# A change to a kernel

A Trainium2 kernel in Tile. Each change is traced through the code before it is run; then its result is given, and at the end why.

## The inputs

From the reference program:

~~~python
D_MODEL = 2048
BATCH = 1
SEQ = 256
DEPTH = 1
MEM_LEN = 256
CHUNK = 64
RET_HEADS = 4
RET_DK = 256
RET_DV = 256
GLA_HEADS = 4
GLA_DK = 128
GLA_DV = 256
GLA_LOWRANK = 16
GLA_TAU = 16.0
MIX_WIDTH = RET_HEADS * RET_DV + GLA_HEADS * GLA_DV
ROPE_BASE = 10000.0
MEM_HEADS = 4
MEM_HEAD_DIM = D_MODEL // MEM_HEADS
N_GROUPS = 4
EXPERTS_PER_GROUP = 8
N_EXPERTS = N_GROUPS * EXPERTS_PER_GROUP
EXPERT_FF = 512
FINE_TOP_K = 2
MOE_BLOCK = 128
LN_EPS = 1e-5
DEEPNORM_ALPHA = (2 * DEPTH) ** 0.25
DEEPNORM_BETA = (8 * DEPTH) ** -0.25
IN_SIZES = (RET_HEADS * RET_DK, RET_HEADS * RET_DK, RET_HEADS * RET_DV, RET_HEADS * RET_DV,
            GLA_HEADS * GLA_DK, GLA_HEADS * GLA_DK, GLA_HEADS * GLA_DV, GLA_HEADS * GLA_DV,
            GLA_LOWRANK)
IN_WIDTH = sum(IN_SIZES)
kernel_name = "hymba_retnet_gla_hmoe_deepnorm"
_drawn_inputs = setup_inputs
def setup_inputs(seed: int = 0) -> dict:
    key = jax.random.key(seed)
    ks = jax.random.split(key, 26)
    nrm = jax.random.normal
    L, D = DEPTH, D_MODEL
    offset = jax.random.randint(ks[2], (BATCH, 1), 0, 1024, dtype=jnp.int32)
    positions = offset + jnp.arange(SEQ, dtype=jnp.int32)[None, :]
    return {
        "x": nrm(ks[0], (BATCH, SEQ, D), jnp.float32),
        "mem": nrm(ks[1], (BATCH, MEM_LEN, D), jnp.float32),
        "positions": positions,
        "w_in": nrm(ks[3], (L, D, IN_WIDTH)) * D ** -0.5,
        "w_gla_a2": nrm(ks[4], (L, GLA_LOWRANK, GLA_HEADS * GLA_DK)) * GLA_LOWRANK ** -0.5,
        "b_gla_a": 0.1 * nrm(ks[5], (L, GLA_HEADS * GLA_DK)),
        "g_gla_norm": 1.0 + 0.02 * nrm(ks[6], (L, GLA_DV)),
        "w_mix_out": nrm(ks[7], (L, MIX_WIDTH, D)) * MIX_WIDTH ** -0.5 * DEEPNORM_BETA,
        "ln1_g": 1.0 + 0.02 * nrm(ks[8], (L, D)),
        "ln1_b": 0.02 * nrm(ks[9], (L, D)),
        "w_mq": nrm(ks[10], (L, D, D)) * D ** -0.5,
        "w_mk": nrm(ks[11], (L, D, D)) * D ** -0.5,
        "w_mv": nrm(ks[12], (L, D, D)) * D ** -0.5,
        "w_mo": nrm(ks[13], (L, D, D)) * D ** -0.5 * DEEPNORM_BETA,
        "ln2_g": 1.0 + 0.02 * nrm(ks[14], (L, D)),
        "ln2_b": 0.02 * nrm(ks[15], (L, D)),
        "w_route_group": nrm(ks[16], (L, D, N_GROUPS)) * D ** -0.5,
        "b_route_group": 0.01 * nrm(ks[17], (L, N_GROUPS)),
        "w_route_expert": nrm(ks[18], (L, D, N_EXPERTS)) * D ** -0.5,
        "b_route_expert": 0.01 * nrm(ks[19], (L, N_GROUPS, EXPERTS_PER_GROUP)),
        "w_exp_gate": nrm(ks[20], (L, N_EXPERTS, D, EXPERT_FF)) * D ** -0.5,
        "w_exp_up": nrm(ks[21], (L, N_EXPERTS, D, EXPERT_FF)) * D ** -0.5,
        "w_exp_down": nrm(ks[22], (L, N_EXPERTS, EXPERT_FF, D)) * EXPERT_FF ** -0.5 * DEEPNORM_BETA,
        "ln3_g": 1.0 + 0.02 * nrm(ks[23], (L, D)),
        "ln3_b": 0.02 * nrm(ks[24], (L, D)),
    }
def setup_inputs(seed=0):
    import zlib
    import numpy as np
    out = dict(_drawn_inputs(seed))
    spreads = {}
    factors = {'b_gla_a': 4.42,
     'g_gla_norm': 8.0,
     'b_route_group': 26.7,
     'b_route_expert': 13.577,
     'ln3_g': 8.314,
     'ln3_b': 8.186}
    for name, (base, spread) in spreads.items():
        noise = np.random.default_rng([zlib.crc32(name.encode()), seed]).standard_normal(out[name].shape)
        drawn = base * np.exp(spread * noise) if base else spread * noise
        out[name] = __import__('jax').numpy.asarray(drawn.astype(out[name].dtype))
    for name, factor in factors.items():
        out[name] = (out[name] * factor).astype(out[name].dtype)
    return out
~~~

## The kernel

This version passes the check below.

~~~python
import math
from contextlib import ExitStack
import numpy as np
import concourse.bass as bass
import concourse.tile as tile
from concourse import mybir
from concourse._compat import with_exitstack
F32 = mybir.dt.float32
F32R = mybir.dt.float32r
I32 = mybir.dt.int32
AF = mybir.ActivationFunctionType
OP = mybir.AluOpType
AX = mybir.AxisListType
PSUM = bass.MemoryType.PSUM
D = 2048
T = 256
EPS = 1e-5
ALPHA = 2.0 ** 0.25
NE = 32
FF = 512
CAP = 32
NU = 19
def bcast_rows(ap1d, n, off=0, parts=128):
    return bass.AP(tensor=ap1d.tensor, offset=ap1d.offset + off, ap=[[0, parts], [1, n]])
@with_exitstack
def layer(ctx: ExitStack, tc: tile.TileContext, a, out, dbg=None):
    nc = tc.nc
    pe, act, dve, pool, sp = nc.tensor, nc.scalar, nc.vector, nc.gpsimd, nc.sync
    cp = ctx.enter_context(tc.tile_pool(name="cp", bufs=1))
    up = ctx.enter_context(tc.tile_pool(name="up", bufs=NU))
    sm = ctx.enter_context(tc.tile_pool(name="sm", bufs=2))
    ps = ctx.enter_context(tc.tile_pool(name="ps", bufs=4, space=PSUM))
    ctx.enter_context(tc.manual_schedule())
    if dbg is None:
        dbg = lambda *_: None
    def unit(shape, dt=F32, name="u"):
        return up.tile(shape, dt, name=name, tag="u")
    def s1(name, shape=(128, T), dt=F32):
        return sm.tile(list(shape), dt, name=name, tag="s1", bufs=6)
    def s2(name, shape=(128, 2, T), dt=F32):
        return sm.tile(list(shape), dt, name=name, tag="s2", bufs=10)
    def acc_ps(shape=(128, 512)):
        return ps.tile(list(shape), F32, name="acc", tag="acc")
    def aux_ps(shape):
        return ps.tile(list(shape), F32, name="aux", tag="aux")
    mm = pe.matmul
    x2 = a["x"][0]
    mem2 = a["mem"][0]
    w_in = a["w_in"][0]
    w_mix, w_mq, w_mk, w_mv, w_mo = (a[n][0] for n in ("w_mix_out", "w_mq", "w_mk", "w_mv", "w_mo"))
    pieces, raws, splits = [], {}, {}
    state = dict(loaded=0, split=0, ahead=2)
    def dense_piece(w, c0, nk, ncol, k0):
        ap = w.rearrange("(k p) f -> p k f", p=128)[:, k0:k0 + nk, c0:c0 + ncol]
        def load():
            t = unit([128, nk, ncol], name="wr")
            sp.dma_start(out=t, in_=ap)
            return t
        pieces.append((load, nk, ncol))
        return len(pieces) - 1
    def ensure_load(n):
        while state["loaded"] < min(n, len(pieces)):
            i = state["loaded"]
            raws[i] = pieces[i][0]()
            state["loaded"] += 1
    def ensure_split(n):
        while state["split"] < min(n, state["ndense"]):
            i = state["split"]
            ensure_load(i + 1)
            _, nk, ncol = pieces[i]
            hi = unit([128, nk, ncol], F32R, name="wh")
            lo = unit([128, nk, ncol], F32R, name="wl")
            act.activation(hi, raws[i], AF.Copy)
            dve.tensor_tensor(lo, raws[i], hi.bitcast(F32), op=OP.subtract)
            splits[i] = (hi, lo)
            del raws[i]
            state["split"] += 1
    def get_split(i):
        ensure_split(i + 2)
        ensure_load(i + 2 + state["ahead"])
        return splits.pop(i)
    bgq = []
    flags = set()
    def need(f):
        while f not in flags:
            yield False
    def step():
        for g in list(bgq):
            try:
                if next(g) is not False:
                    return True
            except StopIteration:
                bgq.remove(g)
                return True
        return False
    def drain(gens=None):
        if gens is None:
            while bgq:
                assert step(), "background stuck"
        else:
            for g in gens:
                for r in g:
                    assert r is not False
    def l1_block(ids, xT, evac, nbg=2):
        accs = [acc_ps() for _ in range(2)]
        for q, i in enumerate(ids):
            hi, lo = get_split(i)
            for kc in range(4):
                xt = xT[q][:, kc]
                for t in range(2):
                    xh, xl = xt[:, 0, t * 128:(t + 1) * 128], xt[:, 1, t * 128:(t + 1) * 128]
                    mm(accs[t], xh, hi[:, kc], start=(q == 0 and kc == 0), stop=False)
                    mm(accs[t], xh, lo[:, kc], start=False, stop=False)
                    mm(accs[t], xl, hi[:, kc], start=False, stop=(q == 3 and kc == 3))
            for _ in range(nbg):
                step()
        evac(accs)
    def l2_block(ids, xT, evac, nbg=2):
        accs = [acc_ps() for _ in range(2)]
        for q, i in enumerate(ids):
            hi, lo = get_split(i)
            for kc in range(8):
                K = q * 8 + kc
                xt = xT[K // 4][:, K % 4]
                for f in range(2):
                    wh, wl = hi[:, kc, f * 128:(f + 1) * 128], lo[:, kc, f * 128:(f + 1) * 128]
                    if K < 15:
                        mm(accs[f].rearrange("p (a b) -> p a b", a=2), wh, xt, start=(K == 0), stop=False)
                        mm(accs[f][:, :T], wl, xt[:, 0], start=False, stop=False)
                    else:
                        mm(accs[f][:, :T], wl, xt[:, 0], start=False, stop=False)
                        mm(accs[f].rearrange("p (a b) -> p a b", a=2), wh, xt, start=False, stop=True)
            for _ in range(nbg):
                step()
        evac(accs)
    def l2_sum(dst, acc, scale=None):
        t = s1("l2t")
        if scale is None:
            act.activation(t, acc[:, T:], AF.Copy)
            dve.tensor_tensor(dst, acc[:, :T], t, op=OP.add)
        else:
            act.activation(t, acc[:, T:], AF.Copy, scale=scale)
            dve.scalar_tensor_tensor(dst, acc[:, :T], scale, t, op0=OP.mult, op1=OP.add)
    def l1_ids(w, c0):
        return [dense_piece(w, c0, 4, 512, 4 * q) for q in range(4)]
    def l2_ids(w, c0):
        return [dense_piece(w, c0, 8, 256, 8 * q) for q in range(2)]
    ident = cp.tile([128, 128], F32, name="ident")
    ij = cp.tile([128, T], F32, name="ij")
    pool.iota(ij, pattern=[[1, T]], base=0, channel_multiplier=-1, allow_small_or_imprecise_dtypes=True)
    dve.tensor_scalar(ident, ij[:, :128], 0.0, None, op0=OP.is_equal)
    xtok = [unit([128, D], name=f"xtok{t}") for t in range(2)]
    for t in range(2):
        for c in range(2):
            sp.dma_start(out=xtok[t][:, c * 1024:(c + 1) * 1024],
                         in_=x2[t * 128:(t + 1) * 128, c * 1024:(c + 1) * 1024])
    eps_t = cp.tile([128, 1], F32, name="eps_t")
    pool.memset(eps_t, EPS)
    ones = cp.tile([128, 128], F32, name="ones")
    pool.memset(ones, 1.0)
    RQ, RK, RV, RG, GQ, GK, GV, GG, GL = 0, 1024, 2048, 3072, 4096, 4608, 5120, 6144, 7168
    ids = {}
    for h in range(2):
        ids["gq", h] = l2_ids(w_in, GQ + 256 * h)
        ids["gk", h] = l2_ids(w_in, GK + 256 * h)
    for b in range(2):
        ids["gv", b] = l1_ids(w_in, GV + 512 * b)
    for b in range(2):
        ids["rv", b] = l1_ids(w_in, RV + 512 * b)
    for h in range(4):
        ids["rk", h] = l2_ids(w_in, RK + 256 * h)
        ids["rq", h] = l2_ids(w_in, RQ + 256 * h)
    for b in range(2):
        ids["rg", b] = l1_ids(w_in, RG + 512 * b)
    for b in range(2):
        ids["gg", b] = l1_ids(w_in, GG + 512 * b)
    NK1 = 3
    for b in range(NK1):
        ids["mk", b] = l2_ids(w_mk, 256 * b)
    for b in range(4):
        ids["mix", b] = l1_ids(w_mix, 512 * b)
    for b in range(NK1, 8):
        ids["mk", b] = l2_ids(w_mk, 256 * b)
    for b in range(4):
        ids["mv", b] = l1_ids(w_mv, 512 * b)
    for b in range(8):
        ids["mq", b] = l2_ids(w_mq, 256 * b)
    for b in range(4):
        ids["mo", b] = l1_ids(w_mo, 512 * b)
    state["ndense"] = len(pieces)
    def make_T(src, dst, affine=None, eng_alt=False):
        for q in range(8):
            p = aux_ps([128, 2, T])
            for k in range(2):
                kc = 2 * q + k
                for t in range(2):
                    pe.transpose(p[:, k, t * 128:(t + 1) * 128], src[t][:, kc * 128:(kc + 1) * 128], ident)
            d = dst[q // 2][:, (q % 2) * 2:(q % 2) * 2 + 2]
            if affine is None:
                act.activation(d[:, :, 0], p, AF.Copy)
                dve.tensor_tensor(d[:, :, 1], p, d[:, :, 0].bitcast(F32), op=OP.subtract)
            else:
                g, b = affine
                f = s2("fT")
                for k in range(2):
                    kc = 2 * q + k
                    dve.tensor_scalar(f[:, k], p[:, k], g[:, kc:kc + 1], b[:, kc:kc + 1], op0=OP.mult, op1=OP.add)
                act.activation(d[:, :, 0], f, AF.Copy)
                dve.tensor_tensor(d[:, :, 1], f, d[:, :, 0].bitcast(F32), op=OP.subtract)
            yield True
    def split_T(name):
        return [unit([128, 4, 2, T], F32R, name=f"{name}{i}") for i in range(4)]
    xT = split_T("xT")
    gen = make_T(xtok, xT)
    ensure_load(3)
    for _ in gen:
        pass
    ensure_split(2)
    pos_i = cp.tile([128, T], I32, name="pos_i")
    pool.dma_start(pos_i, bcast_rows(a["positions"][0], T))
    invf = cp.tile([128, 1], F32, name="invf")
    pool.dma_start(invf, a["inv_freq"])
    wgl = cp.tile([128, 16, 16], F32, name="wgl")
    pool.dma_start(wgl, w_in.rearrange("(k p) f -> p k f", p=128)[:, :, GL:GL + 16])
    wa2 = cp.tile([17, 512], F32, name="wa2")
    pool.dma_start(wa2[:16], a["w_gla_a2"][0])
    pool.dma_start(wa2[16:17], a["b_gla_a"])
    gnb = cp.tile([128, 256], F32, name="gnb")
    pool.dma_start(gnb, bcast_rows(a["g_gla_norm"][0], 256))
    lnr = cp.tile([32, 128], F32, name="lnr")
    pool.dma_start(lnr[0:16], a["ln1_g"].rearrange("l (k p) -> (l k) p", p=128))
    pool.dma_start(lnr[16:32], a["ln1_b"].rearrange("l (k p) -> (l k) p", p=128))
    ln2g = cp.tile([128, 16], F32, name="ln2g")
    pool.dma_start(ln2g, a["ln2_g"].rearrange("l (p k) -> (l p) k", k=16))
    ln2b = cp.tile([128, 16], F32, name="ln2b")
    pool.dma_start(ln2b, a["ln2_b"].rearrange("l (p k) -> (l p) k", k=16))
    wr = cp.tile([128, 16, 36], F32, name="wr")
    pool.dma_start(wr[:, :, 0:4], a["w_route_group"][0].rearrange("(p k) f -> p k f", k=16))
    pool.dma_start(wr[:, :, 4:36], a["w_route_expert"][0].rearrange("(p k) f -> p k f", k=16))
    br = cp.tile([128, 36], F32, name="br")
    pool.dma_start(br[:, 0:4], bcast_rows(a["b_route_group"][0], 4))
    pool.dma_start(br[:, 4:36], bcast_rows(a["b_route_expert"][0].rearrange("g e -> (g e)"), 32))
    glh = cp.tile([128, 16, 16], F32R, name="glh")
    gll = cp.tile([128, 16, 16], F32R, name="gll")
    act.activation(glh, wgl, AF.Copy)
    dve.tensor_tensor(gll, wgl, glh.bitcast(F32), op=OP.subtract)
    causal = cp.tile([128, T], F32, name="causal")
    ymask = cp.tile([128, 8, 128], mybir.dt.uint8, name="ymask")
    sincos = cp.tile([128, 2, T], F32, name="sincos")
    Dm = cp.tile([128, 4, 384], F32, name="Dm")
    def bg_consts():
        dve.tensor_scalar(causal, ij, 0.0, None, op0=OP.is_ge)
        ii = s1("ii", (128, 2, 128), I32)
        pool.iota(ii[:, 0], pattern=[[1, 128]], base=0, channel_multiplier=0)
        pool.iota(ii[:, 1], pattern=[[0, 128]], base=0, channel_multiplier=1)
        xo = s1("xo", (128, 128), I32)
        dve.tensor_tensor(xo, ii[:, 0], ii[:, 1], op=OP.bitwise_xor)
        xf = s1("xf", (128, 128))
        dve.tensor_copy(xf, xo)
        dve.tensor_tensor(xf, xf, causal[:, :128], op=OP.mult)
        dve.tensor_copy(ymask[:, 0], causal[:, :128])
        for l in range(7):
            dve.tensor_scalar(ymask[:, 1 + l], xf, float(2 ** l), None, op0=OP.is_ge)
        yield True
        ang = s1("ang")
        nn = s1("nn")
        dve.tensor_copy(ang, pos_i)
        dve.tensor_scalar(ang, ang, invf, None, op0=OP.mult)
        MAGIC = 12582912.0
        dve.tensor_scalar(nn, ang, float(np.float32(1.0 / (2 * math.pi))), MAGIC, op0=OP.mult, op1=OP.add)
        dve.tensor_scalar(nn, nn, MAGIC, None, op0=OP.subtract)
        c1 = 6.28125
        r = 2 * math.pi - c1
        c2 = float(np.float32(math.floor(r * 2 ** 21) / 2 ** 21))
        c3 = float(np.float32(r - c2))
        for c in (c1, c2, c3):
            dve.scalar_tensor_tensor(ang, nn, -c, ang, op0=OP.mult, op1=OP.add)
        yield True
        PI = 3.1415925
        cc = s1("cc")
        dve.tensor_scalar(cc, ang, math.pi / 2, None, op0=OP.add)
        dve.tensor_scalar(nn, cc, math.pi, -2 * math.pi, op0=OP.is_gt, op1=OP.mult)
        dve.tensor_tensor(cc, cc, nn, op=OP.add)
        dve.tensor_scalar(cc, cc, PI, -PI, op0=OP.min, op1=OP.max)
        dve.tensor_scalar(ang, ang, PI, -PI, op0=OP.min, op1=OP.max)
        act.activation(sincos[:, 0], cc, AF.Sin)
        act.activation(sincos[:, 1], ang, AF.Sin)
        yield True
        rel = s1("rel")
        dve.tensor_scalar(rel, ij, 0.0, None, op0=OP.max)
        for h in range(4):
            lg = float(np.log1p(-np.exp2(np.float32(-5.0 - h))).astype(np.float32))
            e = s1("dexp")
            act.activation(e, rel, AF.Exp, scale=lg)
            dve.scalar_tensor_tensor(Dm[:, h, :T], e, 0.0625, causal, op0=OP.mult, op1=OP.mult)
            dve.tensor_copy(Dm[:, h, T:], Dm[:, h, :128])
            if h % 2:
                yield True
        flags.add("consts")
        yield True
    gqk = unit([128, 2, 4, T], name="gqk")
    vt = [unit([128, D], name=f"vt{t}") for t in range(2)]
    mixed = [unit([128, D], name=f"mixed{t}") for t in range(2)]
    rstat = cp.tile([128, 2, 4, 2], F32, name="rstat")
    gss = cp.tile([128, 2, 4], F32, name="gss")
    rrs = cp.tile([128, 2, 8], F32, name="rrs")
    def bg_gla():
        yield from need("glr")
        yield from need("consts")
        pg = aux_ps([128, 2, 16])
        for t in range(2):
            for kc in range(16):
                xt = xT[kc // 4][:, kc % 4]
                xh, xl = xt[:, 0, t * 128:(t + 1) * 128], xt[:, 1, t * 128:(t + 1) * 128]
                mm(pg[:, t], xh, glh[:, kc], start=(kc == 0), stop=False)
                mm(pg[:, t], xh, gll[:, kc], start=False, stop=False)
                mm(pg[:, t], xl, glh[:, kc], start=False, stop=(kc == 15))
        glr = sm.tile([128, 2, 16], F32, name="glr", bufs=1)
        act.activation(glr, pg, AF.Copy)
        yield True
        pt = aux_ps([16, T])
        for t in range(2):
            pe.transpose(pt[:, t * 128:(t + 1) * 128], glr[:, t], ident)
        glrT = cp.tile([32, T], F32, name="glrT")
        pool.memset(glrT, 1.0)
        act.activation(glrT[:16], pt, AF.Copy)
        yield True
        lx = unit([128, 2, 2, 512], name="lx")
        la, ex = lx[:, 0], lx[:, 1]
        for t in range(2):
            pz = aux_ps([128, 512])
            mm(pz, glrT[:17, t * 128:(t + 1) * 128], wa2, start=True, stop=True)
            dve.tensor_scalar(la[:, t], pz, 0.0, None, op0=OP.min)
            act.activation(ex[:, t], pz, AF.Abs)
        yield True
        act.activation(ex, ex, AF.Exp, scale=-1.0)
        act.activation(ex, ex, AF.Ln, bias=1.0)
        dve.tensor_tensor(la, la, ex, op=OP.subtract)
        yield True
        gbE = unit([128, 2, 4, T], name="gbE")
        gb, E = gbE[:, 0], gbE[:, 1]
        for hp in range(2):
            pb = aux_ps([128, 2, T])
            for k in range(2):
                h = 2 * hp + k
                mm(pb[:, k], la[:, 0, h * 128:(h + 1) * 128], causal, start=True, stop=False)
                mm(pb[:, k, 128:], la[:, 1, h * 128:(h + 1) * 128], causal[:, :128], start=False, stop=True)
            act.activation(gb[:, 2 * hp:2 * hp + 2], pb, AF.Copy)
        yield True
        yield from need("gqk")
        dbg("gb", gb)
        gq, gk = gqk[:, 0], gqk[:, 1]
        Sa = unit([128, 3, 4, 128], name="Sa")
        S = [Sa[:, c] for c in range(3)]
        QK = [unit([128, 2, 4, T], name=f"QK{i}") for i in range(2)]
        QL = [t[:, 0] for t in QK]
        KL = [t[:, 1] for t in QK]
        levels = [1, 2, 4, 8, 16, 32, 64]
        def scores(qs, ks, mi):
            for c in range(2):
                p = aux_ps([128, 4, 128])
                for h in range(4):
                    mm(p[:, h], ks[:, h, c * 128:(c + 1) * 128], qs[:, h, c * 128:(c + 1) * 128],
                       start=True, stop=True)
                dve.copy_predicated(S[c], ymask[:, mi][:, None, :].to_broadcast([128, 4, 128]), p)
        def prep(li):
            l = levels[li]
            q, k = QL[li % 2], KL[li % 2]
            bv = gb.rearrange("p h (n two l) -> p (h n) two l", two=2, l=l)
            ev = E.rearrange("p h (n two l) -> p (h n) two l", two=2, l=l)
            n = 4 * T // (2 * l)
            ref = bv[:, :, 0, l - 1:l].to_broadcast([128, n, l])
            dve.tensor_tensor(ev[:, :, 0], ref, bv[:, :, 0], op=OP.subtract)
            dve.tensor_tensor(ev[:, :, 1], bv[:, :, 1], ref, op=OP.subtract)
            act.activation(E, E, AF.Exp, scale=1.0 / 16.0)
            if li < 2:
                dve.tensor_tensor(q, gq, E, op=OP.mult)
                dve.tensor_tensor(k, gk, E, op=OP.mult)
            else:
                v = lambda t: t.rearrange("p h (n two l) -> p (h n) two l", two=2, l=l)
                dve.tensor_tensor(v(q)[:, :, 1], v(gq)[:, :, 1], ev[:, :, 1], op=OP.mult)
                dve.tensor_tensor(v(k)[:, :, 0], v(gk)[:, :, 0], ev[:, :, 0], op=OP.mult)
        for c in range(3):
            pool.memset(S[c], 0.0)
        prep(0)
        yield True
        scores(gq, gk, 0)
        yield True
        for li in range(7):
            if li + 1 < 7:
                prep(li + 1)
            yield True
            scores(QL[li % 2], KL[li % 2], li + 1)
            yield True
        ref = gb[:, :, 127:128].to_broadcast([128, 4, 128])
        dve.tensor_tensor(E[:, :, :128], ref, gb[:, :, :128], op=OP.subtract)
        dve.tensor_tensor(E[:, :, 128:], gb[:, :, 128:], ref, op=OP.subtract)
        act.activation(E, E, AF.Exp, scale=1.0 / 16.0)
        dve.tensor_tensor(QL[0][:, :, 128:], gq[:, :, 128:], E[:, :, 128:], op=OP.mult)
        dve.tensor_tensor(KL[0][:, :, :128], gk[:, :, :128], E[:, :, :128], op=OP.mult)
        yield True
        p = aux_ps([128, 4, 128])
        for h in range(4):
            mm(p[:, h], KL[0][:, h, :128], QL[0][:, h, 128:], start=True, stop=True)
        act.activation(S[2], p, AF.Copy)
        yield True
        yield from need("gv")
        for hp in range(2):
            for t in range(2):
                po = aux_ps([128, 2, 256])
                for k in range(2):
                    h = 2 * hp + k
                    vs = slice(1024 + h * 256, 1024 + (h + 1) * 256)
                    if t == 0:
                        mm(po[:, k], S[0][:, h], vt[0][:, vs], start=True, stop=True)
                    else:
                        mm(po[:, k], S[2][:, h], vt[0][:, vs], start=True, stop=False)
                        mm(po[:, k], S[1][:, h], vt[1][:, vs], start=False, stop=True)
                for k in range(2):
                    h = 2 * hp + k
                    jk = s1("jk")
                    act.activation(jk, po[:, k], AF.Square, accum_out=gss[:, t, h:h + 1])
                dve.tensor_tensor(mixed[t][:, 1024 + hp * 512:1024 + (hp + 1) * 512].rearrange("p (a b) -> p a b", a=2),
                                  po, gnb[:, None, :].to_broadcast([128, 2, 256]), op=OP.mult)
                yield True
        g2 = sm.tile([128, 2, 4], F32, name="g2", bufs=1)
        act.activation(g2, gss, AF.Sqrt, bias=eps_t, scale=1.0 / 256.0)
        dve.reciprocal(rrs[:, :, 4:8], g2)
        flags.add("gla")
        yield True
    rot = {}
    def rotary(h, which):
        def evac(accs):
            t = s2("rt")
            for f in range(2):
                l2_sum(t[:, f], accs[f])
            u = s2("ru")
            w = s2("rw")
            dve.tensor_tensor(u, t, sincos[:, 0:1].to_broadcast([128, 2, T]), op=OP.mult)
            dve.tensor_tensor(w, t, sincos[:, 1:2].to_broadcast([128, 2, T]), op=OP.mult)
            r = s2("r" + which)
            dve.tensor_tensor(r[:, 0], u[:, 0], w[:, 1], op=OP.subtract)
            dve.tensor_tensor(r[:, 1], w[:, 0], u[:, 1], op=OP.add)
            rot[which, h] = r
            flags.add((which, h))
        return evac
    def bg_ret(h):
        yield from need(("q", h))
        q, k = rot["q", h], rot["k", h]
        p = aux_ps([128, 384])
        for d in range(2):
            mm(p[:, :T], k[:, d, :128], q[:, d], start=(d == 0), stop=(d == 1))
        for d in range(2):
            mm(p[:, T:], k[:, d, 128:], q[:, d, 128:], start=(d == 0), stop=(d == 1))
        s = s2("rS", (128, 384))
        dve.tensor_tensor(s, p, Dm[:, h], op=OP.mult)
        yield True
        vs = slice(h * 256, (h + 1) * 256)
        po = aux_ps([128, 2, 256])
        mm(po[:, 0], s[:, :128], vt[0][:, vs], start=True, stop=True)
        mm(po[:, 1], s[:, 128:256], vt[0][:, vs], start=True, stop=False)
        mm(po[:, 1], s[:, 256:], vt[1][:, vs], start=False, stop=True)
        for t in range(2):
            st = sm.tile([128, 6], F32, name="st", bufs=2)
            dve.bn_stats(st, po[:, t])
            dve.bn_aggr(rstat[:, t, h], st)
            act.activation(mixed[t][:, vs], po[:, t], AF.Copy)
        yield True
        if h == 3:
            r2 = sm.tile([128, 2, 4], F32, name="r2", bufs=1)
            act.activation(r2, rstat[:, :, :, 1], AF.Sqrt, bias=eps_t)
            dve.reciprocal(rrs[:, :, 0:4], r2)
            for t in range(2):
                for hh in range(4):
                    m = mixed[t][:, hh * 256:(hh + 1) * 256]
                    dve.tensor_scalar(m, m, rstat[:, t, hh, 0:1], rrs[:, t, hh:hh + 1],
                                      op0=OP.subtract, op1=OP.mult)
            flags.add("ret")
            yield True
    def ev_gqk(which, hp):
        def evac(accs):
            for f in range(2):
                h = 2 * hp + f
                l2_sum(gqk[:, which, h], accs[f], scale=128.0 ** -0.5 if which == 0 else None)
        return evac
    def ev_v(c0):
        def evac(accs):
            for t in range(2):
                act.activation(vt[t][:, c0:c0 + 512], accs[t], AF.Copy)
        return evac
    def ev_gate(c0, gla):
        def evac(accs):
            for t in range(2):
                g = s2("sg", (128, 512))
                act.activation(g, accs[t], AF.Silu)
                m = mixed[t][:, c0:c0 + 512]
                if not gla:
                    dve.tensor_tensor(m, m, g, op=OP.mult)
                else:
                    for k in range(2):
                        h = 4 + (c0 - 1024) // 256 + k
                        mk = m[:, k * 256:(k + 1) * 256]
                        dve.scalar_tensor_tensor(mk, mk, rrs[:, t, h:h + 1], g[:, k * 256:(k + 1) * 256],
                                                 op0=OP.mult, op1=OP.mult)
        return evac
    bgq.append(bg_consts())
    flags.add("glr")
    bgq.append(bg_gla())
    for h in range(4):
        bgq.append(bg_ret(h))
    for h in range(2):
        l2_block(ids["gq", h], xT, ev_gqk(0, h))
        l2_block(ids["gk", h], xT, ev_gqk(1, h))
    flags.add("gqk")
    for b in range(2):
        l1_block(ids["gv", b], xT, ev_v(1024 + 512 * b))
    flags.add("gv")
    for b in range(2):
        l1_block(ids["rv", b], xT, ev_v(512 * b))
    for h in range(4):
        l2_block(ids["rk", h], xT, rotary(h, "k"))
        l2_block(ids["rq", h], xT, rotary(h, "q"))
    drain()
    for b in range(2):
        l1_block(ids["rg", b], xT, ev_gate(512 * b, False))
    dbg("gla_raw", mixed[1])
    mtok = [unit([128, D], name=f"mtok{t}") for t in range(2)]
    for t in range(2):
        sp.dma_start(out=mtok[t], in_=mem2[t * 128:(t + 1) * 128])
    memT = split_T("memT")
    bgq.append(make_T(mtok, memT))
    for b in range(2):
        l1_block(ids["gg", b], xT, ev_gate(1024 + 512 * b, True))
    drain()
    dbg("mixed0", mixed[0])
    dbg("mixed1", mixed[1])
    mT = split_T("mT")
    bgq.append(make_T(mixed, mT))
    kT = [unit([128, 8, T], name=f"kT{i}") for i in range(2)]
    def ev_k(b):
        def evac(accs):
            for f in range(2):
                i = 2 * b + f
                l2_sum(kT[i // 8][:, i % 8], accs[f])
        return evac
    for b in range(NK1):
        l2_block(ids["mk", b], memT, ev_k(b))
    drain()
    h1 = [unit([128, D], name=f"h1_{t}") for t in range(2)]
    lnst = cp.tile([128, 2, 4, 6], F32, name="lnst")
    lnmv = cp.tile([128, 2, 2], F32, name="lnmv")
    lnrs = cp.tile([128, 2, 2], F32, name="lnrs")
    def load_res(b):
        xr = unit([128, 2, 1024], name="xr")
        sp.dma_start(out=xr, in_=x2.rearrange("(t p) d -> p t d", p=128)[:, :, 1024 * b:1024 * b + 1024])
        return xr
    def ev_mix(b, xr):
        def evac(accs):
            for t in range(2):
                d = h1[t][:, 512 * b:512 * b + 512]
                dve.scalar_tensor_tensor(d, xr[:, t, (b % 2) * 512:(b % 2) * 512 + 512], ALPHA, accs[t], op0=OP.mult, op1=OP.add)
                dve.bn_stats(lnst[:, t, b], d)
        return evac
    def ln_rstd():
        for t in range(2):
            dve.bn_aggr(lnmv[:, t], lnst[:, t].rearrange("p a b -> p (a b)"))
        act.activation(lnrs[:, :, 0], lnmv[:, :, 1], AF.Sqrt, bias=eps_t)
        dve.reciprocal(lnrs[:, :, 1], lnrs[:, :, 0])
    def normalize(h):
        ln_rstd()
        nb = sm.tile([128, 1], F32, name="nb", bufs=2)
        dve.scalar_tensor_tensor(nb, lnmv[:, 1, 0:1], -1.0, lnrs[:, 1, 1:2], op0=OP.mult, op1=OP.mult)
        act.activation(h[1], h[1], AF.Identity, scale=lnrs[:, 1, 1:2], bias=nb)
        dve.tensor_scalar(h[0], h[0], lnmv[:, 0, 0:1], lnrs[:, 0, 1:2], op0=OP.subtract, op1=OP.mult)
    for b in range(4):
        if b % 2 == 0:
            xr = load_res(b // 2)
        l1_block(ids["mix", b], mT, ev_mix(b, xr))
    pl = aux_ps([128, 32])
    pe.transpose(pl, lnr, ident[:32, :32])
    ln1T = cp.tile([128, 32], F32, name="ln1T")
    act.activation(ln1T, pl, AF.Copy)
    normalize(h1)
    h1T = split_T("h1T")
    bgq.append(make_T(h1, h1T, affine=(ln1T[:, 0:16], ln1T[:, 16:32])))
    vm = [unit([128, D], name=f"vm{t}") for t in range(2)]
    def ev_vm(b):
        def evac(accs):
            for t in range(2):
                act.activation(vm[t][:, 512 * b:512 * b + 512], accs[t], AF.Copy)
        return evac
    for b in range(NK1, 8):
        l2_block(ids["mk", b], memT, ev_k(b))
    drain()
    def bg_affine(h, g1, b1, scale=None):
        gt = unit([128, D], name="lng")
        bt = unit([128, D], name="lnb")
        sp.dma_start(out=gt, in_=bcast_rows(g1, D))
        sp.dma_start(out=bt, in_=bcast_rows(b1, D))
        yield True
        for t in range(2):
            for c in range(2):
                s = slice(c * 1024, (c + 1) * 1024)
                pool.tensor_tensor(h[t][:, s], h[t][:, s], gt[:, s], op=OP.mult)
                yield True
                pool.tensor_tensor(h[t][:, s], h[t][:, s], bt[:, s], op=OP.add)
                yield True
    for b in range(4):
        l1_block(ids["mv", b], memT, ev_vm(b))
    bgq.append(bg_affine(h1, a["ln1_g"][0], a["ln1_b"][0]))
    oT = split_T("oT")
    ISC = 512.0 ** -0.5
    qTs = {}
    def ev_q(b):
        h, half = divmod(b, 2)
        def evac(accs):
            if half == 0:
                qTs[h] = unit([128, 4, T], name="qT")
            for f in range(2):
                l2_sum(qTs[h][:, 2 * half + f], accs[f])
        return evac
    def bg_att(h):
        q = qTs[h]
        p = aux_ps([128, 2, T])
        for t in range(2):
            for f in range(4):
                i = 4 * h + f
                mm(p[:, t], q[:, f, t * 128:(t + 1) * 128], kT[i // 8][:, i % 8], start=(f == 0), stop=(f == 3))
        mx = sm.tile([128, 4, 2], F32, name="mx", bufs=2)
        dve.tensor_reduce(mx[:, 0], p, axis=AX.X, op=OP.max)
        dve.tensor_scalar(mx[:, 1], mx[:, 0], -ISC, None, op0=OP.mult)
        pr = s2("pr")
        for t in range(2):
            act.activation(pr[:, t], p[:, t], AF.Exp, bias=mx[:, 1, t:t + 1], scale=ISC,
                           accum_out=mx[:, 2, t:t + 1])
        dve.reciprocal(mx[:, 3], mx[:, 2])
        for t in range(2):
            dve.tensor_scalar(pr[:, t], pr[:, t], mx[:, 3, t:t + 1], None, op0=OP.mult)
        yield True
        pp = aux_ps([128, 2, T])
        for m in range(2):
            for t in range(2):
                pe.transpose(pp[:, m, t * 128:(t + 1) * 128], pr[:, t, m * 128:(m + 1) * 128], ident)
        pT = s2("pT")
        act.activation(pT, pp, AF.Copy)
        yield True
        for fp in range(2):
            po = aux_ps([128, 2, T])
            for k in range(2):
                i = 4 * h + 2 * fp + k
                for m in range(2):
                    mm(po[:, k], vm[m][:, i * 128:(i + 1) * 128], pT[:, m], start=(m == 0), stop=(m == 1))
            d = oT[h][:, 2 * fp:2 * fp + 2]
            act.activation(d[:, :, 0], po, AF.Copy)
            dve.tensor_tensor(d[:, :, 1], po, d[:, :, 0].bitcast(F32), op=OP.subtract)
            yield True
    for b in range(8):
        l2_block(ids["mq", b], h1T, ev_q(b))
        if b % 2:
            bgq.append(bg_att(b // 2))
    drain()
    h2 = [unit([128, D], name=f"h2_{t}") for t in range(2)]
    def ev_mo(b):
        def evac(accs):
            for t in range(2):
                d = h2[t][:, 512 * b:512 * b + 512]
                dve.scalar_tensor_tensor(d, h1[t][:, 512 * b:512 * b + 512], ALPHA, accs[t],
                                         op0=OP.mult, op1=OP.add)
                dve.bn_stats(lnst[:, t, b], d)
        return evac
    wg, wu, wd = a["w_exp_gate"][0], a["w_exp_up"][0], a["w_exp_down"][0]
    eids = {}
    def gu_piece(e, q):
        def load():
            t = unit([128, 2, 2, FF], name="gu")
            for s, w in ((0, wg), (1, wu)):
                sp.dma_start(out=t[:, :, s], in_=w[e].rearrange("(p k) f -> p k f", k=16)[:, 2 * q:2 * q + 2])
            return t
        pieces.append((load, 0, 0))
        return len(pieces) - 1
    def dn_piece(e, k):
        def load():
            t = unit([128, D], name="dn")
            sp.dma_start(out=t, in_=wd[e][k * 128:(k + 1) * 128])
            return t
        pieces.append((load, 0, 0))
        return len(pieces) - 1
    for e in range(NE):
        eids[e] = [gu_piece(e, q) for q in range(8)], [dn_piece(e, k) for k in range(4)]
    for b in range(4):
        l1_block(ids["mo", b], oT, ev_mo(b))
    ensure_load(state["ndense"] + 10)
    dbg("h1", h1[1])
    normalize(h2)
    dbg("n2", h2[0])
    hT = [unit([128, 8, T], name=f"hT{i}") for i in range(2)]
    for q in range(8):
        p = aux_ps([128, 2, T])
        for k in range(2):
            kc = 2 * q + k
            for t in range(2):
                pe.transpose(p[:, k, t * 128:(t + 1) * 128], h2[t][:, kc::16], ident)
        for k in range(2):
            kc = 2 * q + k
            d = hT[kc // 8][:, kc % 8]
            if k:
                act.activation(d, p[:, k], AF.Identity, scale=ln2g[:, kc:kc + 1], bias=ln2b[:, kc:kc + 1])
            else:
                dve.tensor_scalar(d, p[:, k], ln2g[:, kc:kc + 1], ln2b[:, kc:kc + 1], op0=OP.mult, op1=OP.add)
    pr_ = [aux_ps([128, 36]) for _ in range(2)]
    for kc in range(16):
        for t in range(2):
            mm(pr_[t], hT[kc // 8][:, kc % 8, t * 128:(t + 1) * 128], wr[:, kc], start=(kc == 0), stop=(kc == 15))
    rt = ctx.enter_context(tc.tile_pool(name="rt", bufs=1))
    def r(shape, name):
        return rt.tile([128] + shape, F32, name=name)
    desc = r([8], "desc")
    pool.iota(desc, pattern=[[-1, 8]], base=8, channel_multiplier=0, allow_small_or_imprecise_dtypes=True)
    io1 = r([CAP], "io1")
    pool.iota(io1, pattern=[[1, CAP]], base=1, channel_multiplier=0, allow_small_or_imprecise_dtypes=True)
    ustr = r([128], "ustr")
    dve.tensor_scalar(ustr, ij[:, :128], 0.0, None, op0=OP.is_gt)
    lg = r([2, 36], "lg")
    for t in range(2):
        dve.tensor_tensor(lg[:, t], pr_[t], br, op=OP.add)
    dbg("lg", lg)
    def bc(ap, shape):
        return ap.to_broadcast([128] + shape)
    def softmax(dst, src, n, nm):
        m, s = r([2, 1], nm + "m"), r([2, 1], nm + "s")
        dve.tensor_reduce(m, src, axis=AX.X, op=OP.max)
        dve.tensor_tensor(dst, src, bc(m, [2, n]), op=OP.subtract)
        act.activation(dst, dst, AF.Exp)
        dve.tensor_reduce(s, dst, axis=AX.X, op=OP.add)
        dve.reciprocal(s, s)
        dve.tensor_tensor(dst, dst, bc(s, [2, n]), op=OP.mult)
    def first_max(oh, p, n, nm):
        m, k = r([2, 1], nm + "x"), r([2, 1], nm + "k")
        dve.tensor_reduce(m, p, axis=AX.X, op=OP.max)
        dve.tensor_tensor(oh, p, bc(m, [2, n]), op=OP.is_equal)
        dve.tensor_tensor(oh, oh, bc(desc[:, None, :n], [2, n]), op=OP.mult)
        dve.tensor_reduce(k, oh, axis=AX.X, op=OP.max)
        dve.tensor_tensor(oh, oh, bc(k, [2, n]), op=OP.is_equal)
        return m
    pgr, oh4 = r([2, 4], "pgr"), r([2, 4], "oh4")
    softmax(pgr, lg[:, :, 0:4], 4, "g")
    psel = first_max(oh4, pgr, 4, "g")
    fsel4, fsel = r([2, 8, 4], "fsel4"), r([2, 8], "fsel")
    dve.tensor_tensor(fsel4, lg[:, :, 4:36].rearrange("p t (g e) -> p t e g", g=4),
                      bc(oh4[:, :, None, :], [2, 8, 4]), op=OP.mult)
    dve.tensor_reduce(fsel, fsel4, axis=AX.X, op=OP.add)
    p8, o1, o2 = r([2, 8], "p8"), r([2, 8], "o1"), r([2, 8], "o2")
    softmax(p8, fsel, 8, "f")
    m1 = first_max(o1, p8, 8, "f1")
    p8b = r([2, 8], "p8b")
    dve.scalar_tensor_tensor(p8b, o1, -2.0, p8, op0=OP.mult, op1=OP.add)
    m2 = first_max(o2, p8b, 8, "f2")
    A = r([2, NE], "A")
    a8 = r([2, 8], "a8")
    dve.tensor_tensor(a8, o1, o2, op=OP.add)
    A4 = A.rearrange("p t (g e) -> p t g e", g=4)
    for t in range(2):
        dve.tensor_tensor(A4[:, t], bc(oh4[:, t, :, None], [4, 8]), bc(a8[:, t, None, :], [4, 8]), op=OP.mult)
    prk = aux_ps([128, 2, NE])
    mm(prk[:, 0], ustr, A[:, 0], start=True, stop=True)
    mm(prk[:, 1], ones, A[:, 0], start=True, stop=False)
    mm(prk[:, 1], ustr, A[:, 1], start=False, stop=True)
    rk1 = r([2, NE], "rk1")
    dve.scalar_tensor_tensor(rk1, prk, 1.0, A, op0=OP.add, op1=OP.mult)
    dbg("rk1", rk1)
    P = unit([128, 2, NE, CAP], name="P")
    def onehot(e0, e1):
        for t in range(2):
            dve.tensor_tensor(P[:, t, e0:e1], bc(io1[:, None, :], [e1 - e0, CAP]),
                              bc(rk1[:, t, e0:e1, None], [e1 - e0, CAP]), op=OP.is_equal)
    GB = 4
    NB = NE // GB
    xe = {}
    def gather(b, evals=2):
        t_ = unit([128, 16, GB * CAP], name="xe")
        for q in range(4):
            p = aux_ps([128, 4, GB * CAP])
            for k in range(4):
                kc = 4 * q + k
                for t in range(2):
                    mm(p[:, k], h2[t][:, kc::16], P[:, t, b * GB:(b + 1) * GB],
                       start=(t == 0), stop=(t == 1))
            for k in range(4):
                kc = 4 * q + k
                if k % 2:
                    act.activation(t_[:, kc], p[:, k], AF.Identity, scale=ln2g[:, kc:kc + 1], bias=ln2b[:, kc:kc + 1])
                else:
                    dve.tensor_scalar(t_[:, kc], p[:, k], ln2g[:, kc:kc + 1], ln2b[:, kc:kc + 1],
                                      op0=OP.mult, op1=OP.add)
            yield True
        xe[b] = t_
    onehot(0, GB)
    for _ in gather(0):
        pass
    onehot(GB, NE)
    W = r([2, NE], "W")
    den, w8, w8b = r([2, 1], "den"), r([2, 8], "w8"), r([2, 8], "w8b")
    dve.tensor_tensor(den, m1, m2, op=OP.add)
    dve.reciprocal(den, den)
    dve.tensor_tensor(den, den, psel, op=OP.mult)
    dve.tensor_tensor(m1, m1, den, op=OP.mult)
    dve.tensor_tensor(m2, m2, den, op=OP.mult)
    dve.tensor_tensor(w8, o1, bc(m1, [2, 8]), op=OP.mult)
    dve.tensor_tensor(w8b, o2, bc(m2, [2, 8]), op=OP.mult)
    dve.tensor_tensor(w8, w8, w8b, op=OP.add)
    W4 = W.rearrange("p t (g e) -> p t g e", g=4)
    for t in range(2):
        dve.tensor_tensor(W4[:, t], bc(oh4[:, t, :, None], [4, 8]), bc(w8[:, t, None, :], [4, 8]), op=OP.mult)
    dbg("W", W)
    GT = unit([128, NB, T], name="GT")
    def bg_gt():
        Pg = unit([128, 2, NE, CAP], name="Pg")
        for t in range(2):
            dve.tensor_tensor(Pg[:, t], P[:, t], bc(W[:, t, :, None], [NE, CAP]), op=OP.mult)
        yield True
        for g in range(0, NB, 2):
            p = aux_ps([128, 2, T])
            for k in range(2):
                for t in range(2):
                    pe.transpose(p[:, k, t * 128:(t + 1) * 128],
                                 Pg[:, t, (g + k) * 4:(g + k + 1) * 4], ident)
            act.activation(GT[:, g:g + 2], p, AF.Copy)
            yield True
    fo = [unit([128, D], name=f"fo{t}") for t in range(2)]
    def bg_resid():
        gt = unit([128, D], name="lng")
        bt = unit([128, D], name="lnb")
        sp.dma_start(out=gt, in_=bcast_rows(a["ln2_g"][0], D))
        sp.dma_start(out=bt, in_=bcast_rows(a["ln2_b"][0], D))
        yield True
        for t in range(2):
            dve.scalar_tensor_tensor(fo[t], h2[t], ALPHA, gt, op0=OP.mult, op1=OP.mult)
            yield True
            dve.scalar_tensor_tensor(fo[t], bt, ALPHA, fo[t], op0=OP.mult, op1=OP.add)
            yield True
    bgq.append(bg_gt())
    bgq.append(bg_resid())
    state["ahead"] = 10
    ys = {}
    def get_raw(i):
        ensure_load(i + state["ahead"])
        return raws.pop(i)
    def combine(g):
        y = ys.pop(g)
        last = g == NB - 1
        for t in range(2):
            for c in range(4):
                p = aux_ps([128, 512])
                mm(p, GT[:, g, t * 128:(t + 1) * 128], y[:, c * 512:(c + 1) * 512], start=True, stop=True)
                d = fo[t][:, c * 512:(c + 1) * 512]
                dve.tensor_tensor(d, d, p, op=OP.add)
                if last:
                    dve.bn_stats(lnst[:, t, c], d)
                if c % 2 and not last:
                    yield True
    for e in range(NE):
        b, s = divmod(e, GB)
        if s == 1 and b + 1 < NB:
            bgq.append(gather(b + 1))
        gu_ids, dn_ids = eids[e]
        pg = acc_ps([128, 256])
        for q in range(8):
            w = get_raw(gu_ids[q])
            for k in range(2):
                kc = 2 * q + k
                for j in range(4):
                    mm(pg[32 * j:32 * j + 32].rearrange("p (a b) -> p a b", a=2),
                       xe[b][:, kc, s * CAP:(s + 1) * CAP], w[:, k, :, 128 * j:128 * j + 128],
                       start=(kc == 0), stop=(kc == 15))
            step()
        sg = sm.tile([128, 128], F32, name="esg", tag="e", bufs=6)
        act.activation(sg, pg[:, :128], AF.Silu)
        hh = sm.tile([128, 128], F32, name="ehh", tag="e", bufs=6)
        dve.tensor_tensor(hh, pg[:, 128:], sg, op=OP.mult)
        step()
        pt = aux_ps([128, 128])
        pe.transpose(pt, hh, ident)
        hht = sm.tile([128, 128], F32, name="eht", tag="e", bufs=6)
        act.activation(hht, pt, AF.Copy)
        py = acc_ps()
        for k in range(4):
            w = get_raw(dn_ids[k])
            for j in range(4):
                mm(py[32 * j:32 * j + 32], hht[:, 32 * k:32 * k + 32], w[:, 512 * j:512 * j + 512],
                   start=(k == 0), stop=(k == 3))
        if s == 0:
            ys[b] = unit([128, D], name="ys")
        for j in range(4):
            src, dst = py[32 * j:32 * j + 32], ys[b][32 * s:32 * s + 32, 512 * j:512 * j + 512]
            if j % 2:
                act.activation(dst, src, AF.Copy)
            else:
                dve.tensor_copy(dst, src)
        if s == GB - 1:
            bgq.append(combine(b))
        if e == NE - 1:
            g3 = unit([128, D], name="g3")
            b3 = unit([128, D], name="b3")
            sp.dma_start(out=g3, in_=bcast_rows(a["ln3_g"][0], D))
            sp.dma_start(out=b3, in_=bcast_rows(a["ln3_b"][0], D))
    drain()
    ln_rstd()
    for c in range(4):
        for t in range(2):
            d = fo[t][:, c * 512:(c + 1) * 512]
            sl = slice(c * 512, (c + 1) * 512)
            dve.scalar_tensor_tensor(d, d, lnmv[:, t, 0:1], g3[:, sl], op0=OP.subtract, op1=OP.mult)
            dve.scalar_tensor_tensor(d, d, lnrs[:, t, 1:2], b3[:, sl], op0=OP.mult, op1=OP.add)
            sp.dma_start(out=out[0, t * 128:(t + 1) * 128, sl], in_=d)
_INS = ["x", "mem", "positions", "w_in", "w_gla_a2", "b_gla_a", "g_gla_norm", "w_mix_out", "ln1_g", "ln1_b",
        "w_mq", "w_mk", "w_mv", "w_mo", "ln2_g", "ln2_b", "w_route_group", "b_route_group", "w_route_expert",
        "b_route_expert", "w_exp_gate", "w_exp_up", "w_exp_down", "ln3_g", "ln3_b"]
def _consts():
    half = 128
    f = np.float32(10000.0) ** (-np.arange(half, dtype=np.float32) / np.float32(half))
    return {"inv_freq": f.astype(np.float32).reshape(128, 1)}
def kernel(**inputs):
    import concourse.bacc as bacc
    from concourse.bass_utils import run_bass_kernel_spmd
    nc = bacc.Bacc("TRN2", target_bir_lowering=False, num_devices=1)
    arrays, aps = {}, {}
    feed = {n: np.ascontiguousarray(inputs[n]) for n in _INS}
    feed.update(_consts())
    for n, v in feed.items():
        arrays[f"in_{n}"] = v
        aps[n] = nc.dram_tensor(f"in_{n}", v.shape, mybir.dt.from_np(v.dtype), kind="ExternalInput").ap()
    out = nc.dram_tensor("out_0", (1, T, D), F32, kind="ExternalOutput").ap()
    with tile.TileContext(nc) as tc:
        layer(tc, aps, out)
    r = run_bass_kernel_spmd(nc, [arrays], core_ids=[0])
    return r.results[0]["out_0"]
~~~

## The check

Each version is built for the chip and then run in the instruction-level simulator with its race detector on. The run must end, and the outputs must be finite and agree with the reference within bounds. A version can fail by a data race, a semaphore race, a deadlock, NaN or inf, wrong values, a read of memory that it has not written, or a refusal by the build. The simulator fills memory that was never written with NaN and refuses most reads of bytes that still belong to an earlier tile. Tile gives a tile its slot at its first write; tiles of one tag take their slots in the order in which the code first writes them, while other ready work may be reordered; a deadlock over slots is found when the kernel is built.

## Change 1, to the kernel above

~~~diff
--- before.py
+++ after.py
@@ -4,6 +4,7 @@
 import concourse.bass as bass
 import concourse.tile as tile
 from concourse import mybir
+from concourse.bass import ds
 from concourse._compat import with_exitstack
 F32 = mybir.dt.float32
 F32R = mybir.dt.float32r
@@ -19,6 +20,8 @@
 NE = 32
 FF = 512
 CAP = 32
+FIRST = 32
+OV_AT = 2
 NU = 19
 def bcast_rows(ap1d, n, off=0, parts=128):
     return bass.AP(tensor=ap1d.tensor, offset=ap1d.offset + off, ap=[[0, parts], [1, n]])
@@ -38,7 +41,7 @@
     def s1(name, shape=(128, T), dt=F32):
         return sm.tile(list(shape), dt, name=name, tag="s1", bufs=6)
     def s2(name, shape=(128, 2, T), dt=F32):
-        return sm.tile(list(shape), dt, name=name, tag="s2", bufs=10)
+        return sm.tile(list(shape), dt, name=name, tag="s2", bufs=9)
     def acc_ps(shape=(128, 512)):
         return ps.tile(list(shape), F32, name="acc", tag="acc")
     def aux_ps(shape):
@@ -813,6 +816,92 @@
         dve.tensor_tensor(W4[:, t], bc(oh4[:, t, :, None], [4, 8]), bc(w8[:, t, None, :], [4, 8]), op=OP.mult)
     dbg("W", W)
     GT = unit([128, NB, T], name="GT")
+    pct = aux_ps([128, NE])
+    mm(pct, ones, A[:, 0], start=True, stop=False)
+    mm(pct, ones, A[:, 1], start=False, stop=True)
+    cmx, thr, nov = r([1], "cmx"), r([8], "thr"), r([1], "nov")
+    dve.tensor_reduce(cmx, pct, axis=AX.X, op=OP.max)
+    pool.iota(thr, pattern=[[CAP, 8]], base=FIRST, channel_multiplier=0, allow_small_or_imprecise_dtypes=True)
+    dve.tensor_scalar(thr, thr, cmx, None, op0=OP.is_lt)
+    dve.tensor_reduce(nov, thr, axis=AX.X, op=OP.add)
+    nit = rt.tile([128, 1], I32, name="nit")
+    dve.tensor_scalar(nit, nov, float(NE), None, op0=OP.mult)
+    cur = r([2], "cur")
+    pool.memset(cur[:, 0:1], 0.0)
+    pool.memset(cur[:, 1:2], float(FIRST))
+    ioe = r([NE], "ioe")
+    pool.iota(ioe, pattern=[[1, NE]], base=0, channel_multiplier=0, allow_small_or_imprecise_dtypes=True)
+    def overflow():
+        n = nc.values_load(nit[0:1, 0:1], min_val=0, max_val=8 * NE,
+                           skip_runtime_bounds_check_because="a sum of eight comparisons times NE")
+        with tc.For_i(0, n, 1) as i:
+            e = i % NE
+            sel, rs, ws, ge = r([NE], "osel"), r([2, 1], "ors"), r([2, 1], "ows"), r([1], "oge")
+            jk = r([2, NE], "ojk")
+            dve.tensor_scalar(sel, ioe, cur[:, 0:1], None, op0=OP.is_equal)
+            for dst, src in ((rs, rk1), (ws, W)):
+                dve.tensor_tensor(jk, src, bc(sel[:, None, :], [2, NE]), op=OP.mult)
+                dve.tensor_reduce(dst, jk, axis=AX.X, op=OP.add)
+            dve.tensor_scalar(rs, rs, cur[:, 1:2], None, op0=OP.subtract)
+            oP, oG = r([2, CAP], "oP"), r([2, CAP], "oG")
+            for t in range(2):
+                dve.tensor_scalar(oP[:, t], ov1, rs[:, t], None, op0=OP.is_equal)
+                dve.tensor_scalar(oG[:, t], oP[:, t], ws[:, t], None, op0=OP.mult)
+            dve.tensor_scalar(cur[:, 0:1], cur[:, 0:1], 1.0, None, op0=OP.add)
+            dve.tensor_scalar(ge, cur[:, 0:1], float(NE), None, op0=OP.is_ge)
+            for k, v in ((0, -float(NE)), (1, float(CAP))):
+                dve.scalar_tensor_tensor(cur[:, k:k + 1], ge, v, cur[:, k:k + 1], op0=OP.mult, op1=OP.add)
+            px = aux_ps([128, 16, CAP])
+            for kc in range(16):
+                for t in range(2):
+                    mm(px[:, kc], h2[t][:, kc::16], oP[:, t], start=(t == 0), stop=(t == 1))
+            ox = s2("ox", (128, 16, CAP))
+            for kc in range(16):
+                dve.tensor_scalar(ox[:, kc], px[:, kc], ln2g[:, kc:kc + 1], ln2b[:, kc:kc + 1],
+                                  op0=OP.mult, op1=OP.add)
+            pt = aux_ps([CAP, T])
+            for t in range(2):
+                pe.transpose(pt[:, t * 128:(t + 1) * 128], oG[:, t], ident)
+            oGT = s1("oGT", (CAP, T))
+            act.activation(oGT, pt, AF.Copy)
+            pg = acc_ps([128, 256])
+            for q in range(8):
+                w = unit([128, 2, 2, FF], name="gu")
+                for s, ww in ((0, wg), (1, wu)):
+                    sp.dma_start(out=w[:, :, s], in_=ww[ds(e, 1)].rearrange("o (p k) f -> p (o k) f", k=16)[:, 2 * q:2 * q + 2])
+                for k in range(2):
+                    kc = 2 * q + k
+                    for j in range(4):
+                        mm(pg[32 * j:32 * j + 32].rearrange("p (a b) -> p a b", a=2),
+                           ox[:, kc], w[:, k, :, 128 * j:128 * j + 128], start=(kc == 0), stop=(kc == 15))
+            sg = sm.tile([128, 128], F32, name="esg", tag="e", bufs=6)
+            act.activation(sg, pg[:, :128], AF.Silu)
+            hh = sm.tile([128, 128], F32, name="ehh", tag="e", bufs=6)
+            dve.tensor_tensor(hh, pg[:, 128:], sg, op=OP.mult)
+            ph = aux_ps([128, 128])
+            pe.transpose(ph, hh, ident)
+            hht = sm.tile([128, 128], F32, name="eht", tag="e", bufs=6)
+            act.activation(hht, ph, AF.Copy)
+            py = acc_ps()
+            for k in range(4):
+                w = unit([128, D], name="dn")
+                sp.dma_start(out=w, in_=wd[ds(e, 1)].rearrange("o (k p) f -> p (o k) f", p=128)[:, k])
+                for j in range(4):
+                    mm(py[32 * j:32 * j + 32], hht[:, 32 * k:32 * k + 32], w[:, 512 * j:512 * j + 512],
+                       start=(k == 0), stop=(k == 3))
+            oy = unit([CAP, D], name="oy")
+            for j in range(4):
+                act.activation(oy[:, 512 * j:512 * j + 512], py[32 * j:32 * j + 32], AF.Copy)
+            for t in range(2):
+                for c in range(4):
+                    p = aux_ps([128, 512])
+                    mm(p, oGT[:, t * 128:(t + 1) * 128], oy[:, c * 512:(c + 1) * 512], start=True, stop=True)
+                    d = fo[t][:, c * 512:(c + 1) * 512]
+                    dve.tensor_tensor(d, d, p, op=OP.add)
+    ov1 = r([CAP], "ov1")
+    pool.iota(ov1, pattern=[[1, CAP]], base=1, channel_multiplier=0, allow_small_or_imprecise_dtypes=True)
+    if FIRST < CAP:
+        pool.memset(io1[:, FIRST:], -1.0)
     def bg_gt():
         Pg = unit([128, 2, NE, CAP], name="Pg")
         for t in range(2):
@@ -898,6 +987,8 @@
                 dve.tensor_copy(dst, src)
         if s == GB - 1:
             bgq.append(combine(b))
+        if e == OV_AT:
+            overflow()
         if e == NE - 1:
             g3 = unit([128, D], name="g3")
             b3 = unit([128, D], name="b3")
~~~

### Trace

1. Hunks in order.
   - Import `ds`.
   - Constants `FIRST = 32`, `OV_AT = 2`.
   - Tag "s2" goes from 10 to 9 buffers.
   - After `GT`: a counts matmul into an aux bank, tiles `cmx, thr, nov, nit, cur, ioe` in pool `rt`, and a function `overflow()` with a run-time loop. The loop uses tags u, s1, s2, e, acc and aux, plus `rt` tiles.
   - `ov1` iota; a memset guarded by `FIRST < CAP`.
   - A call to `overflow()` after expert 2.

2. Does "s2" at 9 starve? The largest user is `rotary`, which takes `rt, ru, rw` and a kept `r`, with `bg_ret` to free the kept pair.
   - `bg_consts` takes 7 steps (6 yields and the stop) and `bg_gla` 29.
   - The four gq/gk blocks give 16 steps: 7 for consts, 5 for gla, then gla waits on "gqk".
   - The gv blocks give 16 steps, taking gla to yield 21. The rv blocks give 16, of which gla needs 8. So gla is gone before rk.
   - rk0 and rq0 leave two kept tiles. In rk1 the 4 steps run `bg_ret(0)` (2 yields and the stop) before the rk1 evacuation.
   - The peak is about 5 or 6: kept k, three temporaries, new q, and `rS`.
   - Later users (`fT`, `sg`, `pr`, `pT`, `ox`) hold one or two at a time. Nine is enough.

3. Space, since the pool totals run close. Per-partition bytes, each tile rounded up to 32:
   - up: 19 × 8192 = 155648.
   - sm: s1 6144, s2 9 × 2048 = 18432, e 3072, small ones 384; total 28032.
   - cp: 24192, of which `Dm` is 6144, `wr` 2304, and `wa2` and `sincos` 2048 each.
   - These total 207872 against about 208 KiB, leaving about 5,000 for `rt`.
   - Old `rt` tiles are 2912. With ten s2 buffers about 2,900 was left, so the old version just fits.
   - New `rt` tiles: eight of 32 (256), `ioe`, `osel`, `ov1` at 128 (384), `ojk`, `oP`, `oG` at 256 (768); total 1408.
   - 4320 is below about 5,000, so about 600 bytes remain. The cut to 9 buffers is what pays for the addition.

4. Count chain. `mm(pct, ones, A[:, 0], start=True...)` then `A[:, 1]` puts the tokens per expert on every partition. `ones` is written by memset early and `A` by the A4 products. `cmx` is the maximum. `thr` is 32, 64, ..., 256, compared `is_lt` with `cmx`; `nov` sums the ones; `nit = nov * 32` as int32.
   The unchanged kernel only has slots for ranks 1 to 32 and passes, so no expert's count visibly exceeds 32 on the checked input. Then nov = 0 and the loop makes zero trips. If the count were 40, 32 < 40 gives 32 trips.

5. Is `fo` written before the loop adds to it? `bg_gt` takes 6 steps and `bg_resid` 6. Expert 0 gives 8 + 1 = 9 steps; expert 1 appends `gather(1)` and gives 9 more. Steps 1 to 12 finish both generators and steps 13 to 17 finish the gather. By the end of expert 2 `fo` is complete; `combine(0)` is appended only after expert 3.

6. Does tag "u" deadlock at the call? Live then: h2 ×2, P, GT, fo ×2, xe[0] (needed by expert 3), xe[1], ys[0] = 9. For the raws, `ensure_load(i + 10)` followed by `pop(i)` leaves 9 loaded and not yet consumed at expert 2's last dn. The total is 18 of 19. `Pg`, `lng` and `lnb` have had their last reads.
   One slot remains for the loop body. `w` for q = 0 is loaded and read by 8 matmuls, then q = 1 takes the slot, through q = 7, then the four dn tiles.
   Does `oy` need a second slot? It is first written by `act.activation(oy..., py...)`, after the last dn matmul, so dn's slot is free. No later u tile exists in the body. One slot serves serially: slow, not cyclic.

7. PSUM. `px` [128, 16, 32] fp32 is 2048 bytes, one bank. Each kc pair opens and closes before the next start, so clearing the bank's bits loses no open sum, the PSUM rule in the Trainium skill. `pt` [32, 256], `ph` and the `p` tiles fit one bank each; aux has four. `pg` and `py` use acc as the main expert code does. None is held across a wait for its own tag.

8. Operands.
   - `oGT[:, t*128:...]` has K = 32 at partition 0 and `oy` is 32 rows at partition 0; they agree.
   - `oG[:, t]` [128, 32] transposes to [32, 128].
   - `rs[:, t]` is [128, 1] fp32, a legal pointer scalar.
   - gpsimd touches only SBUF here (iota, memset).
   - The ACT copy from `py[32j:]` to `oy` partition 0 starts at multiples of 32.
   - `ds(e, 1)` gives [1, 2048, 512]; `(o k)` with o of size 1 gives [128, 16, 512], sliced to [128, 2, 512], matching `w[:, :, s]`. The down form gives [128, 2048].
   - Whether the builder merges a unit axis and evaluates `i % NE` lies in undisplayed code; nothing printed contradicts it.

9. Loop arithmetic, if it ran. Trip 0: cur = (0, 32), so rank 33 becomes 1 and matches `ov1`; tokens not on the expert give −32 and match nothing. Trip 16 uses expert 16. In trip 31 cur[0] becomes 32, `ge` = 1, and cur becomes (0, 64). `i % 32` agrees with cur[0] throughout. `ojk` is rewritten only after its reduce, with Tile tracking both.

10. New names: `ov1` is bound and written before the call, although after the `def`. `nit` and `cur` are written before it. `rk1` and `W` are complete. `io1` is untouched, as 32 < 32 is false. Loop locals `e`, `s`, `w` belong to `overflow` and do not disturb the outer ones.

11. Prefetch DMAs into the 9 raws may be in flight when the loop is reached. Their slots belong to live tiles, so the body cannot take them. Semaphores and the loop barrier are generated by Tile, none by hand. With zero trips, `fo` keeps the residual and later code is unchanged.

12. Weighing: no fault was found. The riskiest new access is the body's `unit` tiles with one free slot, closed by `oy` being first written only after the last dn matmul; space is closed at 4320 of about 5,000 bytes. The remaining risk is builder behaviour with a dynamic loop under manual scheduling. The forecast is that the version passes.

Verdict before the run: it passes the check (chance of passing: 78 in 100).

### Result

The version deadlocked.

~~~text
DeadlockException: Deadlock detected!
Tile gu_6836 (needed by I-6747, BassTileLoopBlock from kernel.py::837) is waiting for a slot of tag 'u' of pool 'up' (bufs=19); only 18 of that tag's slots are held (by GT_6253, P_6181, dn_6730, fo0_6273, fo1_6274, gu_6645, gu_6656, gu_6667, gu_6678, gu_6689, gu_6709, gu_6716, gu_6723, h2_0_5486, h2_1_5487, xe_6184, xe_6477, ys_6428), but this control-flow block can't start until as many are free as its body uses.
If the tiles on a line above must be live at the same time, raise bufs= for their tag or give some of them another tag.
  line 1024, in kernel: with tile.TileContext(nc) as tc:
~~~

## Trying a fix

The message says that the `BassTileLoopBlock` starts only once tag `u` of pool `up` has as many free slots as its body uses. Eighteen of 19 are held: `h2` twice, `P`, `GT`, `fo` twice, `xe` twice, `ys`, eight prefetched `gu` and one `dn`. One is free, so the body uses more than one. The added `overflow()` makes eight `w` tiles named `gu`, four named `dn` and one `oy`, 13 in all, under that tag; how many the block reserves is not printed. Step 6 took them to pass through one slot in turn, which the block did not grant. One repair is to hold the body to one slot. Reusing one tile does so whatever the rule of reservation, and leaves the prefetch alone, where a smaller `ahead` frees at most nine more.

~~~diff
--- before.py
+++ after.py
@@ -866,6 +866,6 @@
             act.activation(oGT, pt, AF.Copy)
             pg = acc_ps([128, 256])
+            w = unit([128, 2, 2, FF], name="gu")
             for q in range(8):
-                w = unit([128, 2, 2, FF], name="gu")
                 for s, ww in ((0, wg), (1, wu)):
                     sp.dma_start(out=w[:, :, s], in_=ww[ds(e, 1)].rearrange("o (p k) f -> p (o k) f", k=16)[:, 2 * q:2 * q + 2])
@@ -884,11 +884,11 @@
             act.activation(hht, ph, AF.Copy)
             py = acc_ps()
+            w = w.rearrange("p a b f -> p (a b f)")
             for k in range(4):
-                w = unit([128, D], name="dn")
                 sp.dma_start(out=w, in_=wd[ds(e, 1)].rearrange("o (k p) f -> p (o k) f", p=128)[:, k])
                 for j in range(4):
                     mm(py[32 * j:32 * j + 32], hht[:, 32 * k:32 * k + 32], w[:, 512 * j:512 * j + 512],
                        start=(k == 0), stop=(k == 3))
-            oy = unit([CAP, D], name="oy")
+            oy = w[:CAP]
             for j in range(4):
                 act.activation(oy[:, 512 * j:512 * j + 512], py[32 * j:32 * j + 32], AF.Copy)
~~~

The body now creates one `u` tile, and one slot is free at the block. Each overwrite of `w`, by a load or by the copies into `oy`, follows the matmuls that read the old bytes, and Tile orders it. The flat view has 2 × 2 × 512 = 2048 columns, as `dn` needs, and no space is added. Tags `aux`, `acc`, `e`, `s1` and `s2` have no unread tiles at the call. What remains is a hidden fault of the dynamic loop. A pass is likely. Chance of passing: 80 in 100.

The patched version passed the check.

The patched version passes, which confirms that a body with one `u` tile fits the one free slot. How many slots the old body reserved for its 13 tiles stays unknown; the number of tiles alone does not give it, since the patched body still makes 11 `aux` tiles over four slots and builds. The patch cures the fault and keeps the change, but each load of `w` in the body must now wait for the matmuls that read the bytes it overwrites. By step 4 the checked input likely makes zero trips, so the reuse of `w` was likely not executed; nor was it run on a chip. A smaller `ahead` before the call, which frees at most nine more, is untried.

## Why change 1 failed

The message gives the deciding rule: a run-time loop is one block, and it waits until as many slots are free as its body uses, apart from those that tiles of its body, here `h2` and `fo`, already hold. The prefetched pieces and `xe[0]` are next read by expert 3, which the code writes after the loop under `tc.manual_schedule()`, so the block waits for releases that come only after it: a cycle. Before the change no run-time loop stood here, and each tile took its slot alone, at its first write.

On a chip. The build stops while the instructions are being ordered, so no program exists and nothing reaches a chip.

The trace in hindsight. Step 6 went wrong. Its count of 18 of 19 is exact, but it then ran the body tile by tile and closed with "One slot serves serially: slow, not cyclic." That assumes that a loop acquires slots one tile at a time, like straight-line code. No printed line supports this: the whole body sits under `with tc.For_i(0, n, 1) as i:`. Counting the tiles that its `unit(` calls make (8 + 4 + 1 = 13) against one free slot would have raised the question, though not settled how many slots the block asks for; the patched version makes one.

Step 11 held the other half. It noted that the prefetched slots belong to live tiles, "so the body cannot take them", yet did not ask when they are released: in expert 3, after the loop. Step 4's zero trips give no relief, since the block is scheduled at build whatever the trip count. Step 12 names the right access and then rests on step 6's false close. The byte total in step 3 recounts correctly.

To carry over. When a run-time loop is inserted into a kernel that prefetches through a shared tag, count the tag's free slots at that point and compare them with all the slots its body uses beyond those that its tiles already hold, since the block starts only when those are free. Under `tc.manual_schedule()`, tiles loaded before the loop and read after it cannot supply them.
